# A change to a kernel

A Trainium2 kernel in Tile. Each change is traced through the code before it is run; then its result is given, and at the end why.

## The inputs

From the reference program:

~~~python
D_MODEL = 1024
BATCH = 1
SEQ = 256
DEPTH = 2
N_MIXERS = 2
N_META = 16
D_FF = 2816
CONV_WIDTH = 3
HEAD_DIM = 64
V_DIM = 2 * HEAD_DIM
N_HEADS = D_MODEL // (2 * HEAD_DIM)
ROT_DIM = HEAD_DIM // 4
ROPE_THETA = 500000.0
Q_BLOCK = 128
FRONT_PAD = Q_BLOCK - N_META
N_CONV_LAYERS = (DEPTH + N_MIXERS - 1) // N_MIXERS
N_ATTN_LAYERS = DEPTH // N_MIXERS
NORM_EPS = 1e-6
SUBLN_EPS = 1e-5
NEG_INF = -1e30
DEPTH_2 = 1
HEAD_DIM_2 = 128
DSA_HEADS = 4
MOBA_HEADS = 4
IDX_HEADS = 8
IDX_DIM = 64
DSA_TOPK_MAX = 256
MOBA_BLOCK = 256
MOBA_TOPK = 3
D_FF_2 = -(-8 * D_MODEL // 768) * 256
ROPE_THETA_2 = 10000.0
EPS = 1e-6
NEG = -1e30
DSA_Q_BLOCK = 128
MOBA_Q_BLOCK = 32
DSA_W = DSA_HEADS * HEAD_DIM_2
MOBA_W = MOBA_HEADS * HEAD_DIM_2
IN_SIZES = (DSA_W, DSA_W, DSA_W, IDX_HEADS * IDX_DIM, IDX_DIM, IDX_HEADS,
            MOBA_W, MOBA_W, MOBA_W, D_MODEL, D_MODEL)
IN_W = sum(IN_SIZES)
N_MOD = 6
_drawn_inputs = setup_inputs
def setup_inputs(seed=0):
    out = dict(first_inputs(seed))
    for name, value in second_inputs(seed + 1).items():
        if name != "x":
            out[name + "_2"] = value
    return out
def setup_inputs(seed=0):
    import zlib
    import numpy as np
    out = dict(_drawn_inputs(seed))
    spreads = {}
    factors = {'attn_subln_g': 4.648,
     'ln_ffn2': 3.121,
     'b_mod_2': 3.16,
     'g_mix_norm_2': 8.0,
     'g_ffn_norm_2': 6.875,
     'g_q_dsa_2': 8.0,
     'g_k_dsa_2': 8.0,
     'g_q_moba_2': 8.0,
     'g_k_moba_2': 8.0}
    for name, (base, spread) in spreads.items():
        noise = np.random.default_rng([zlib.crc32(name.encode()), seed]).standard_normal(out[name].shape)
        drawn = base * np.exp(spread * noise) if base else spread * noise
        out[name] = __import__('jax').numpy.asarray(drawn.astype(out[name].dtype))
    for name, factor in factors.items():
        out[name] = (out[name] * factor).astype(out[name].dtype)
    return out
~~~

## The kernel

This version passes the check below. Parts that the changes do not touch are left out, as marked.

~~~python
import math
from contextlib import ExitStack
import numpy as np
import concourse.bass as bass
import concourse.tile as tile
from concourse import mybir
from concourse._compat import with_exitstack
F32 = mybir.dt.float32
F32R = mybir.dt.float32r
BF = mybir.dt.bfloat16
AF = mybir.ActivationFunctionType
ALU = mybir.AluOpType
AX = mybir.AxisListType
D = 1024
DT = D // 128
SEQ = 256
META = 16
TOK = SEQ + META
DFF = 2816
FT = DFF // 128
HEADS = 8
EPS = 1e-6
SUB_EPS = 1e-5
LAMBDA_INIT = 0.8 - 0.6 * math.exp(-0.3 * 1)
NEG = -1e30
TAKEN = -3e38
TOPK = 64
IDX_SCALE = (8 ** -0.5) * (64 ** -0.5)
LOOK = 3
RAW = 4
COLS = {}
# ... lines 32 to 38 left out
NCOLS = _n
def a_order(kind):
    ncols, kts, first = A_STAGES[kind]
    tiles = []
    c = 0
    g = first
    while c < ncols:
        n = min(g, ncols - c)
        kt = kts[c % len(kts)]
        tiles += [(c + i, k) for k in range(kt) for i in range(n)]
        c += n
        g = 1
    return tiles
def a_depth(kind, c):
    kts = A_STAGES[kind][1]
    return kts[c % len(kts)]
A_STAGES = {
# ... lines 56 to 65 left out
SEQUENCE = [
# ... lines 67 to 70 left out
B_UNITS = 14
def stage_units(kind):
    if kind == "b2":
        return B_UNITS + 1
    return len(a_order(kind)) // 16
STD_UNITS = sum(stage_units(k) for k, _ in SEQUENCE) - 1
@with_exitstack
def block_kernel(ctx, tc, a, out):
    nc = tc.nc
    V, S, G, P = nc.vector, nc.scalar, nc.gpsimd, nc.tensor
    const = ctx.enter_context(tc.tile_pool(name="const", bufs=1))
    wp = ctx.enter_context(tc.tile_pool(name="wp", bufs=LOOK + 1))
    big = ctx.enter_context(tc.tile_pool(name="big", bufs=1))
    sc = ctx.enter_context(tc.tile_pool(name="sc", bufs=2))
    sm = ctx.enter_context(tc.tile_pool(name="sm", bufs=4))
    pp = ctx.enter_context(tc.tile_pool(name="pp", bufs=8, space=bass.MemoryType.PSUM))
    ctx.enter_context(tc.manual_schedule())
    def bank(name="bank"):
        return pp.tile([128, 512], F32, tag="ps", name=name)
    cols = const.tile([128, NCOLS], F32, name="cols")
    ident = const.tile([128, 128], F32, name="ident")
    identb = const.tile([128, 128], BF, name="identb")
    ones = const.tile([128, 1], F32, name="ones")
    half = const.tile([128, 4], F32, name="half")
    tri = const.tile([128, 128], F32, name="tri")
    trib = const.tile([128, 128], BF, name="trib")
    h = const.tile([128, DT, TOK], F32, name="h")
    modT = const.tile([128, 48], F32, name="modT")
    lamc = const.tile([128, 1], F32, name="lamc")
    post = const.tile([128, 2, 3, DT], F32, name="post")
    def col(name, j=0, n=1):
        o = COLS[name][0]
        return cols[:, o + j:o + j + n]
# ... lines 104 to 109 left out
    for kind, _ in SEQUENCE:
# ... lines 111 to 123 left out
    whi, wlo = {}, {}
    macc = {}
    csil = const.tile([128, DT], F32, name="csil")
    def push_dma(to=None):
        while st["dma"] < len(loads) and st["dma"] < st["use"] + RAW:
            i = st["dma"]
            kind, _, src = loads[i]
            r = wp.tile([128, 2048], F32, tag="raw", name="raw", bufs=RAW)
# ... lines 132 to 144 left out
    seq = [0]
    def later(d, fn):
        seq[0] += 1
        pending.append((st["slot"] + d, seq[0], fn))
    def mod_finish(j):
        acc = macc.pop(j)
        def go():
            p = bank("pmod")
            for i in range(2):
                P.transpose(p[:, i * 128:(i + 1) * 128], acc[:, 0, i * 128:(i + 1) * 128], ident)
            for i in range(2):
                S.activation(p[:, i * 128:(i + 1) * 128], p[:, i * 128:(i + 1) * 128], AF.Copy,
                             accum_out=modT[:, 2 * j + i:2 * j + i + 1])
            G.tensor_tensor(modT[:, 2 * j:2 * j + 2], modT[:, 2 * j:2 * j + 2], col("bmod", 2 * j, 2), op=ALU.add)
        G.tensor_tensor(acc[:, 0], acc[:, 0], acc[:, 1], op=ALU.add)
        later(24, go)
    def low():
        if st["lo"] is not None:
            f, st["lo"] = st["lo"], None
            f()
    def advance():
        del raws[st["use"]]
        st["use"] += 1
        st["part"] = 0
        push_dma()
    def split_part(limit):
# ... lines 171 to 173 left out
        kind, uu, _ = loads[st["use"]]
# ... lines 175 to 178 left out
        if kind == "m":
            if part == 0:
                macc[uu] = sc.tile([128, 2, 256], F32, tag="macc", name="macc")
# ... lines 182 to 195 left out
        if part == 0:
            whi[uu] = wp.tile([128, 2048], F32R, tag="whi", name="whi")
            wlo[uu] = wp.tile([128, 2048], F32R, tag="wlo", name="wlo")
# ... lines 199 to 203 left out
        def go():
            V.tensor_tensor(lo[:, s], r[:, s], hi[:, s], op=ALU.subtract)
            if last:
                advance()
# ... lines 208 to 211 left out
    def pump(limit):
        while split_part(limit):
            pass
    def slot(quiet=False):
        st["slot"] += 1
        g = st["slot"]
        due = sorted(p for p in pending if p[0] <= g)
        for p in due:
            pending.remove(p)
            p[2]()
        if quiet or g % 4:
            return
        uu, off = divmod(g, 16)
        nxt = loads[st["use"]] if st["use"] < len(loads) else None
        if off in (4, 12):
            if not (nxt and nxt[0] == "m"):
                split_part(uu + LOOK)
        elif nxt and (nxt[0] == "m" or nxt[1] < uu + LOOK):
            split_part(uu + LOOK)
    def flush():
        while pending:
            pending.sort()
            pending.pop(0)[2]()
    def ready(uu):
        while st["use"] < len(loads) and (loads[st["use"]][0] == "m" or loads[st["use"]][1] <= uu):
            if loads[st["use"]][0] == "m" and uu in whi:
                break
            split_part(uu)
    def mm3(p, wh, wl, xh, xl, first, last):
        P.matmul(p, lhsT=wh, rhs=xh, start=first, stop=False)
        P.matmul(p, lhsT=wh, rhs=xl, start=False, stop=False)
        P.matmul(p, lhsT=wl, rhs=xh, start=False, stop=last)
    def stage_a(si, xh, xl, n_of, done, tail=None):
        kind, _ = SEQUENCE[si]
# ... lines 246 to 248 left out
        for i, (c, k) in enumerate(order):
            kt = a_depth(kind, c)
            uu, j = base + i // 16, i % 16
            if j == 0:
                ready(uu)
            if k == 0:
                ps[c] = bank("col")
            h_, l_, n = n_of(c, k, xh, xl)
            s = slice(j * 128, (j + 1) * 128)
            mm3(ps[c][:, :n], whi[uu][:, s], wlo[uu][:, s], h_, l_, k == 0, k == kt - 1)
            if j == 15:
                del whi[uu], wlo[uu]
            if k == kt - 1:
                done(c, ps.pop(c))
            if tail is not None and i == len(order) - 4:
                tail()
            slot(quiet=tail is not None and i >= len(order) - 3)
    OFFS = {TOK: ((0, 0, 16), (16, 16, 128), (144, 144, 128)), SEQ: ((0, 0, 128), (128, 128, 128))}
    def col_sums(p, t, T, first, last):
        for j, (o, _, _) in enumerate(OFFS[T]):
            P.matmul(p[:, j:j + 1], lhsT=t[:, o:o + 128], rhs=ones, start=first and j == 0,
                     stop=last and j == len(OFFS[T]) - 1, skip_group_check=True)
    def stat_fin(p, T, scale, eps):
        n = len(OFFS[T])
        v = sm.tile([128, 4], F32, tag="stv", name="stv")
        V.tensor_scalar(v[:, :n], p[:, :n], scale, eps, op0=ALU.mult, op1=ALU.add)
        r = sm.tile([128, 4], F32, tag="str", name="str")
        G.tensor_tensor(r[:, :n], v[:, :n], half[:, :n], op=ALU.pow)
        return r
    def stat_cols(parts, T, scale, eps):
        p = bank("pst")
        for i, t in enumerate(parts):
            col_sums(p, t, T, i == 0, i == len(parts) - 1)
        return stat_fin(p, T, scale, eps)
    def stat_bcast(r, T):
        p = bank("pbc")
        for j, (_, d, _) in enumerate(OFFS[T]):
            P.transpose(p[:, d:d + 128], r[:, j:j + 1].to_broadcast([128, 128]), ident)
        return p
    def split_xk(xh, xl, hv, k, gname):
        S.activation(xh[:, k], hv[:, k], AF.Copy, scale=col(gname, k))
        V.scalar_tensor_tensor(xl[:, k], hv[:, k], col(gname, k), xh[:, k], op0=ALU.mult, op1=ALU.subtract)
    def square_into(acc, hv, k, T, eng):
        if k == 0:
            S.activation(acc[:, :T], hv[:, 0], AF.Square)
        else:
            q = sc.tile([128, TOK], F32, tag="sq", name="sq", bufs=3)
            S.activation(q[:, :T], hv[:, k], AF.Square)
            eng.tensor_tensor(acc[:, :T], acc[:, :T], q[:, :T], op=ALU.add)
    def new_acc():
        return sc.tile([128, TOK], F32, tag="acc", name="acc")
    def postnorm_evac(T, pcol):
        fg = big.tile([128, DT, T], F32, tag="fg", name="fg")
        acc = new_acc()
        X = {}
        def done(c, p):
            if c == 0:
                S.activation(acc[:, :T], p[:, :T], AF.Square)
            else:
                q = sc.tile([128, TOK], F32, tag="sq", name="sq", bufs=3)
                S.activation(q[:, :T], p[:, :T], AF.Square)
                if c == DT - 1:
                    X["q"] = q
                    V.tensor_scalar(fg[:, c], p[:, :T], pcol(c), None, op0=ALU.mult)
                    return
                later(2, lambda: V.tensor_tensor(acc[:, :T], acc[:, :T], q[:, :T], op=ALU.add))
            S.activation(fg[:, c], p[:, :T], AF.Copy, scale=pcol(c))
        def tail():
            X["p"] = bank("pst")
            col_sums(X["p"], acc, T, True, False)
        def finish(hv, gname, need_r2=False):
            flush()
            col_sums(X["p"], X["q"], T, False, True)
            r = stat_fin(X["p"], T, 1.0 / D, EPS)
            pb = stat_bcast(r, T)
            rs = sc.tile([128, TOK], F32, tag="rs", name="rs", bufs=1)
            V.tensor_tensor(fg[:, 0], fg[:, 0], pb[:, :T], op=ALU.mult)
            S.activation(rs[:, :T], pb[:, :T], AF.Copy)
            xh = big.tile([128, DT, T], F32R, tag="xh", name="xh") if gname else None
            xl = big.tile([128, DT, T], F32R, tag="xl", name="xl") if gname else None
            nd = 3
            for k in range(nd, DT):
                G.tensor_tensor(fg[:, k], fg[:, k], rs[:, :T], op=ALU.mult)
            a2 = new_acc() if gname else None
            sq = []
            def hi(k):
                if gname:
                    S.activation(xh[:, k], hv[:, k], AF.Copy, scale=col(gname, k))
            def lo(k):
                if gname:
                    V.scalar_tensor_tensor(xl[:, k], hv[:, k], col(gname, k), xh[:, k], op0=ALU.mult,
                                           op1=ALU.subtract)
            def square(k):
                if gname:
                    square_into(a2, hv, k, T, G)
                else:
                    q = sc.tile([128, TOK], F32, tag="sq", name="sq", bufs=3)
                    S.activation(q[:, :T], hv[:, k], AF.Square)
                    col_sums(X["p2"], q, T, k == 0, k == DT - 1)
            if not gname:
                X["p2"] = bank("pst")
            for k in range(DT):
                if 0 < k < nd:
                    V.tensor_tensor(fg[:, k], fg[:, k], rs[:, :T], op=ALU.mult)
                V.tensor_tensor(hv[:, k], hv[:, k], fg[:, k], op=ALU.add)
                hi(k)
                if k >= 1:
                    lo(k - 1)
                    if k >= 2:
                        square(k - 2)
            lo(DT - 1)
            square(DT - 2)
            square(DT - 1)
            if not gname:
                return X["p2"]
            return xh, xl, deferred(a2, T, need_r2)
        return done, tail, finish
    def deferred(acc, T, need_r2=False):
        R = {}
        def go():
            R["col"] = stat_cols([acc], T, 1.0 / D, EPS)
        def go2():
            p = stat_bcast(R["col"], T)
            b = sc.tile([128, TOK], F32, tag="rb", name="rb", bufs=1)
            S.activation(b[:, :T], p[:, :T], AF.Copy)
            R["b"] = b
            if need_r2:
                b2 = sc.tile([128, TOK], F32, tag="rb2", name="rb2", bufs=1)
                V.tensor_tensor(b2[:, :T], b[:, :T], b[:, :T], op=ALU.mult)
                R["b2"] = b2
        later(24, go)
        later(29, go2)
        return R
    def plain(T):
        return lambda c, k, xh, xl: (xh[:, k], xl[:, k], T)
    def split_out(dh, dl, z, scale=None):
        if scale is None:
            S.activation(dh, z, AF.Copy)
            V.tensor_tensor(dl, z, dh, op=ALU.subtract)
        else:
            S.activation(dh, z, AF.Copy, scale=scale)
            V.scalar_tensor_tensor(dl, z, scale, dh, op0=ALU.mult, op1=ALU.subtract)
    def ffn(si, xh, xl, T, R, done2, tail2=None):
        with tc.tile_pool(name="ffn", bufs=1) as fp:
            ah = fp.tile([128, FT, TOK], F32R, name="ah")
            al = fp.tile([128, FT, TOK], F32R, name="al")
            ffn_body(si, xh, xl, T, R, done2, tail2, ah, al)
    def ffn_body(si, xh, xl, T, R, done2, tail2, ah, al):
        keep = {}
        def done(c, p):
# ... lines 399 to 403 left out
            s = sc.tile([128, TOK], F32, tag="sg", name="sg")
            u_ = sc.tile([128, TOK], F32, tag="us", name="us")
            if R is not None:
                g_ = sc.tile([128, TOK], F32, tag="gs", name="gs")
                V.tensor_tensor(g_[:, :T], pg[:, :T], R["b"][:, :T], op=ALU.mult)
                S.activation(s[:, :T], g_[:, :T], AF.Silu)
                V.tensor_tensor(u_[:, :T], pu[:, :T], R["b"][:, :T], op=ALU.mult)
            else:
                S.activation(s[:, :T], pg[:, :T], AF.Silu)
            def e1():
                V.tensor_tensor(u_[:, :T], s[:, :T], u_[:, :T] if R is not None else pu[:, :T], op=ALU.mult)
                S.activation(ah[:, m, :T], u_[:, :T], AF.Copy)
            def e2():
                V.tensor_tensor(al[:, m, :T], u_[:, :T], ah[:, m, :T], op=ALU.subtract)
            later(2, e1)
            later(5, e2)
        stage_a(si, xh, xl, plain(T), done)
        stage_a(si + 1, ah, al, lambda c, k, xh_, xl_: (xh_[:, k, :T], xl_[:, k, :T], T), done2, tail2)
    push_dma()
    G.memset(half, -0.5)
    G.memset(ones, 1.0)
    S.activation(csil, col("c", 0, DT), AF.Silu)
    nc.gpsimd.dma_start(ident, a["ident"])
    nc.gpsimd.dma_start(tri, a["tri"])
    xh = big.tile([128, DT, TOK], F32R, tag="xh", name="xh")
    xl = big.tile([128, DT, TOK], F32R, tag="xl", name="xl")
    for k in range(DT):
        split_xk(xh, xl, h, k, "f100")
        if k < 4:
            split_part(0)
    a0 = new_acc()
    for k in range(DT):
        square_into(a0, h, k, TOK, G)
        if k % 2:
            split_part(1)
    R = deferred(a0, TOK)
    G.tensor_copy(identb, ident)
    G.tensor_copy(trib, tri)
    for l in range(2):
        for i, p_ in enumerate(("f1", "mx", "f2")):
            G.tensor_scalar(post[:, l, i], col(f"{p_}{l}1", 0, DT), 1.0 if p_ == "mx" else 0.5, None, op0=ALU.mult)
    def pcol(l, i):
        return lambda c: post[:, l, i, c:c + 1]
    done, tail, finish = postnorm_evac(TOK, pcol(0, 0))
    ffn(0, xh, xl, TOK, R, done, tail)
    xh, xl, R = finish(h, "mx00", need_r2=True)
    mp = ctx.enter_context(ExitStack())
    mx = mp.enter_context(tc.tile_pool(name="conv", bufs=1))
    z2 = mx.tile([128, 2, DT, TOK], F32R, name="z2")
    zh, zl = z2[:, 0], z2[:, 1]
    keep = {}
    def conv_done(c, p):
# ... lines 456 to 460 left out
        t = sc.tile([128, TOK], F32, tag="gs", name="cv")
        uu_ = sc.tile([128, TOK], F32, tag="us", name="uu")
        y = sc.tile([128, TOK], F32, tag="sg", name="yy")
        b = sc.tile([128, TOK], F32, tag="pn", name="bb", bufs=3)
        V.tensor_tensor(t, pc_[:, :TOK], R["b2"], op=ALU.mult)
        V.tensor_tensor(uu_, px_[:, :TOK], t, op=ALU.mult)
        S.activation(y, uu_, AF.Copy, scale=col("cw2", m))
        V.tensor_tensor(b, pb_[:, :TOK], R["b"], op=ALU.mult)
        later(2, lambda: conv2(m, y, uu_, b))
    def conv2(m, y, uu_, b):
        V.scalar_tensor_tensor(y[:, 1:], uu_[:, :TOK - 1], col("cw1", m), y[:, 1:], op0=ALU.mult, op1=ALU.add)
        V.scalar_tensor_tensor(y[:, 2:], uu_[:, :TOK - 2], col("cw0", m), y[:, 2:], op0=ALU.mult, op1=ALU.add)
        V.tensor_tensor(y, b, y, op=ALU.mult)
        S.activation(zh[:, m], y, AF.Copy)
        later(2, lambda: V.tensor_tensor(zl[:, m], y, zh[:, m], op=ALU.subtract))
# ... lines 476 to 479 left out
    xh, xl, R = finish(h, "f200")
    done, tail, finish = postnorm_evac(TOK, pcol(0, 2))
    ffn(4, xh, xl, TOK, R, done, tail)
    xh, xl, R = finish(h, "f110")
    done, tail, finish = postnorm_evac(TOK, pcol(1, 0))
    ffn(6, xh, xl, TOK, R, done, tail)
    xh, xl, R = finish(h, "mx10")
    mp = ctx.enter_context(ExitStack())
    mx = mp.enter_context(tc.tile_pool(name="attn", bufs=1))
    at2 = mp.enter_context(tc.tile_pool(name="attn2", bufs=2))
    tabs = mx.tile([128, 6, TOK], F32, name="tabs")
    rot, rr = tabs[:, 0:2], tabs[:, 2:6]
    nc.gpsimd.dma_start(rot, a["rot"])
    lrow = mx.tile([128, 256], F32, name="lrow")
    nc.gpsimd.dma_start(lrow, bass.AP(tensor=a["lam"].tensor, offset=a["lam"].offset, ap=[[0, 128], [1, 256]]))
    subg = const.tile([128, 1], F32, name="subg")
    z3 = mx.tile([128, 2, DT, SEQ], F32R, name="z3")
    zh, zl = z3[:, 0], z3[:, 1]
    def attn_consts():
        t = at2.tile([128, 64], F32, tag="l64", name="l64")
        l2 = sm.tile([128, 4], F32, tag="l2", name="l2")
# ... lines 501 to 508 left out
        for i in range(2):
            V.tensor_tensor(rr[:, i], rot[:, i], R["b"], op=ALU.mult)
            V.tensor_scalar(rr[:, 2 + i], rr[:, i], 0.125, None, op0=ALU.mult)
    later(30, attn_consts)
    SHUF = [(i + 8) if i < 8 else (i - 8) if i < 16 else i for i in range(32)]
    def head(hd, pq, pk, pv):
        X = {}
        def rope(p, lo, hi, ti, name):
            n = hi - lo
            s = sc.tile([128, TOK], F32, tag="sg", name="rs")
            V.stream_shuffle(s[:, :n], p[:, :n], SHUF)
            t = at2.tile([128, TOK], F32, tag=name, name=name)
            V.tensor_tensor(t[:, :n], p[:, :n], rr[:, ti, lo:hi], op=ALU.mult)
            V.tensor_tensor(s[:, :n], s[:, :n], rr[:, ti + 1, lo:hi], op=ALU.mult)
            V.tensor_tensor(t[:, :n], t[:, :n], s[:, :n], op=ALU.add)
            return t
        def s_q():
            X["q"] = rope(pq, META, TOK, 2, "aq")
        def s_k():
            X["k"] = rope(pk, 0, TOK, 0, "ak")
        def s_v():
            vr = sc.tile([128, TOK], F32, tag="gs", name="vr")
            S.activation(vr, pv[:, :TOK], AF.Copy)
            X["vr"] = vr
        def s_vt():
            p = bank("pvt")
            for j, (o, _, _) in enumerate(OFFS[TOK]):
                P.transpose(p[:, j * 128:(j + 1) * 128], X["vr"][:, o:o + 128], ident)
            vt = at2.tile([128, 3, 128], F32, tag="vt", name="vt")
            S.activation(vt[:16, 0], p[:16, 0:128], AF.Copy, scale=R["col"][:16, 0:1])
            for j in (1, 2):
                S.activation(vt[:, j], p[:, j * 128:(j + 1) * 128], AF.Copy, scale=R["col"][:, j:j + 1])
            X["vt"] = vt
        def score(p, o, c, qt):
            nk = META + 128 * (qt + 1)
            P.matmul(p[:, o:o + nk], lhsT=X["q"][64 * c:64 * c + 64, qt * 128:(qt + 1) * 128],
                     rhs=X["k"][64 * c:64 * c + 64, 0:nk], start=True, stop=False)
            P.matmul(p[:, o + nk - 128:o + nk], lhsT=identb, rhs=trib, start=False, stop=True)
        def s_sc(c):
            p = bank("psc")
            score(p, 0, c, 0)
            score(p, 144, c, 1)
            if c == 0:
                X["mx"] = sm.tile([128, 4], F32, tag="mx", name="mx")
                X["sum"] = sm.tile([128, 4], F32, tag="sum", name="sum")
                X["e"] = at2.tile([128, 2, 144 + 272], F32, tag="ee", name="ee")
            for qt, s in ((0, slice(0, 144)), (1, slice(144, 416))):
                j = 2 * qt + c
                V.tensor_reduce(X["mx"][:, j:j + 1], p[:, s], axis=AX.X, op=ALU.max, negate=True)
                S.activation(X["e"][:, c, s], p[:, s], AF.Exp, bias=X["mx"][:, j:j + 1],
                             accum_out=X["sum"][:, j:j + 1])
        def s_a():
            r = sm.tile([128, 4], F32, tag="rcp", name="rcp")
            V.reciprocal(r, X["sum"])
            rl = sm.tile([128, 2], F32, tag="rcl", name="rcl")
            V.tensor_scalar(rl, r[:, 1:4:2], lamc, None, op0=ALU.mult)
            e = X["e"]
            for qt, s in ((0, slice(0, 144)), (1, slice(144, 416))):
                V.tensor_scalar(e[:, 1, s], e[:, 1, s], rl[:, qt:qt + 1], None, op0=ALU.mult)
                V.scalar_tensor_tensor(e[:, 0, s], e[:, 0, s], r[:, 2 * qt:2 * qt + 1], e[:, 1, s],
                                       op0=ALU.mult, op1=ALU.add)
        def s_at():
            e = X["e"]
            pm, pk_ = bank("patm"), bank("patk")
            P.transpose(pm[:, 0:128], e[:, 0, 0:128], ident)
            P.transpose(pm[:, 128:256], e[:, 0, 144:272], ident)
            P.transpose(pk_[:, 0:128], e[:, 0, 16:144], ident)
            P.transpose(pk_[:, 128:256], e[:, 0, 160:288], ident)
            P.transpose(pk_[:, 256:384], e[:, 0, 288:416], ident)
            am = at2.tile([16, 256], F32, tag="am", name="am")
            at = at2.tile([128, 384], F32, tag="at", name="at")
            S.activation(am, pm[:16, 0:256], AF.Copy)
            S.activation(at, pk_[:, 0:384], AF.Copy)
            X["am"], X["at"] = am, at
        def s_pv():
            am, at, vt = X["am"], X["at"], X["vt"]
            p = bank("ppv")
            P.matmul(p[:, 0:128], lhsT=am[:, 0:128], rhs=vt[:16, 0], start=True, stop=False)
            P.matmul(p[:, 0:128], lhsT=at[:, 0:128], rhs=vt[:, 1], start=False, stop=True)
            P.matmul(p[:, 128:256], lhsT=am[:, 128:256], rhs=vt[:16, 0], start=True, stop=False)
            P.matmul(p[:, 128:256], lhsT=at[:, 128:256], rhs=vt[:, 1], start=False, stop=False)
            P.matmul(p[:, 128:256], lhsT=at[:, 256:384], rhs=vt[:, 2], start=False, stop=True)
            q = sc.tile([128, TOK], F32, tag="sq", name="sq", bufs=3)
            ss = sm.tile([128, 2], F32, tag="ss", name="ss")
            for j in range(2):
                S.activation(q[:, 0:128], p[:, j * 128:(j + 1) * 128], AF.Square, accum_out=ss[:, j:j + 1])
            v_ = sm.tile([128, 2], F32, tag="ssv", name="ssv")
            V.tensor_scalar(v_, ss, 1.0 / 128, SUB_EPS, op0=ALU.mult, op1=ALU.add)
            r = sm.tile([128, 2], F32, tag="ssr", name="ssr")
            G.tensor_tensor(r, v_, half[:, 0:2], op=ALU.pow)
            o = at2.tile([128, 256], F32, tag="os", name="os")
            for j in range(2):
                S.activation(o[:, j * 128:(j + 1) * 128], p[:, j * 128:(j + 1) * 128], AF.Copy,
                             scale=r[:, j:j + 1])
            X["o"] = o
        def s_ot():
            p = bank("pot")
            for j in range(2):
                P.transpose(p[:, j * 128:(j + 1) * 128], X["o"][:, j * 128:(j + 1) * 128], ident)
            split_out(zh[:, hd], zl[:, hd], p[:, :256], scale=subg)
        for d, f in ((1, s_v), (1, s_q), (1, s_k), (6, s_vt), (10, lambda: s_sc(0)), (12, lambda: s_sc(1)),
                     (20, s_a), (26, s_at), (33, s_pv), (41, s_ot)):
            later(d, f)
    keep2 = {}
    def qkv_done(c, p):
        keep2[c] = p
        hd = c // 3
        if c % 3 == 2:
            head(hd, *(keep2.pop(3 * hd + i) for i in range(3)))
    def qkv_n(c, k, xh_, xl_):
        if c % 3 == 0:
            return xh_[:, k, META:], xl_[:, k, META:], SEQ
        return xh_[:, k], xl_[:, k], TOK
    stage_a(8, xh, xl, qkv_n, qkv_done)
# ... lines 623 to 626 left out
    xh, xl, R = finish(hx, "f210")
# ... lines 628 to 630 left out
    def mod(i, k=0, n=1):
        return modT[:, 8 * i + k:8 * i + k + n]
    gsc = const.tile([128, 2, DT], F32, name="gsc")
    for i, (m, g) in enumerate(((1, "gm"), (4, "gf"))):
        V.scalar_tensor_tensor(gsc[:, i], mod(m, 0, DT), 1.0, col(g, 0, DT), op0=ALU.add, op1=ALU.mult)
    def modnorm(i, pst):
        r = stat_fin(pst, SEQ, 1.0 / D, EPS)
        pb = stat_bcast(r, SEQ)
        rs = sc.tile([128, TOK], F32, tag="rs", name="rs", bufs=1)
        xh = big.tile([128, DT, SEQ], F32R, tag="xh", name="xh")
        xl = big.tile([128, DT, SEQ], F32R, tag="xl", name="xl")
        t = big.tile([128, DT, SEQ], F32, tag="fg", name="xn")
        V.tensor_tensor(t[:, 0], hx[:, 0], pb[:, :SEQ], op=ALU.mult)
        S.activation(rs[:, :SEQ], pb[:, :SEQ], AF.Copy)
        for k in range(3, DT):
            G.tensor_tensor(t[:, k], hx[:, k], rs[:, :SEQ], op=ALU.mult)
        def lo(k):
            V.tensor_tensor(xl[:, k], t[:, k], xh[:, k], op=ALU.subtract)
        for k in range(DT):
            if 0 < k < 3:
                V.tensor_tensor(t[:, k], hx[:, k], rs[:, :SEQ], op=ALU.mult)
            V.tensor_scalar(t[:, k], t[:, k], gsc[:, i, k:k + 1], mod(3 * i, k), op0=ALU.mult, op1=ALU.add)
            S.activation(xh[:, k], t[:, k], AF.Copy)
            if k:
                lo(k - 1)
        lo(DT - 1)
        return xh, xl
    xh, xl = modnorm(0, pst2)
    mp = ctx.enter_context(ExitStack())
    mx = mp.enter_context(tc.tile_pool(name="b2", bufs=1))
    sp = ctx.enter_context(ExitStack())
    at2 = sp.enter_context(tc.tile_pool(name="b2s", bufs=2))
    pre = mx.tile([128, 8, 128], F32, tag="bra", name="pre")
    rot2 = pre[:, 0:4].rearrange("p (f c) d -> p f c d", f=2)
    grow = pre[:, 4:8]
    roti = mx.tile([128, 2, 2, 64], F32, name="roti")
    kiT = mx.tile([128, SEQ], F32, name="kiT")
    wi = mx.tile([128, 2, 8], F32, name="wi")
    nc.gpsimd.dma_start(rot2, a["rot2"])
    nc.gpsimd.dma_start(roti, a["roti"])
    nc.gpsimd.dma_start(grow, a["grow"])
    rg = big.tile([128, 4, 2, 2, 128], F32, tag="fg", name="rg")
    def b_consts():
        for i in range(4):
            if i in (0, 2):
                V.tensor_scalar(grow[:, i], grow[:, i], 128 ** -0.5, None, op0=ALU.mult)
            for c in range(2):
                V.tensor_tensor(rg[:, i, 0, c], rot2[:, 0, c], grow[:, i], op=ALU.mult)
                for hf in range(2):
                    V.tensor_tensor(rg[:, i, 1, c, 64 * hf:64 * hf + 64], rot2[:, 1, c, 64 * hf:64 * hf + 64],
                                    grow[:, i, 64 * (1 - hf):64 * (2 - hf)], op=ALU.mult)
    later(20, b_consts)
    qiT = mx.tile([128, 4, SEQ], F32, name="qiT")
    msk = mx.tile([128, 2, 256], BF, name="msk")
    o2 = mx.tile([128, 2, 8, SEQ], F32R, name="o2")
    oh, ol = o2[:, 0], o2[:, 1]
    def idx_rope(dst, src, nh, c):
        n = nh * 64
        ck = roti[:, 0, c][:, None, :].to_broadcast([128, nh, 64])
        t = sc.tile([128, 256], F32, tag="gs", name="it")
        V.tensor_tensor(t[:, :n].rearrange("p (h d) -> p h d", d=64), src.rearrange("p (h d) -> p h d", d=64), ck,
                        op=ALU.mult)
        s4 = src.rearrange("p (h f d) -> p h f d", f=2, d=32)
        t2 = sc.tile([128, 256], F32, tag="us", name="it2")
        d4 = t2[:, :n].rearrange("p (h f d) -> p h f d", f=2, d=32)
        for f in range(2):
            sk = roti[:, 1, c, 32 * f:32 * f + 32][:, None, :].to_broadcast([128, nh, 32])
            V.tensor_tensor(d4[:, :, f], s4[:, :, 1 - f], sk, op=ALU.mult)
        V.tensor_tensor(dst, t[:, :n], t2[:, :n], op=ALU.add)
    def qi_done(uq, c, p):
        t = at2.tile([128, 256], F32, tag="os", name="qr")
        idx_rope(t, p[:, 0:256], 4, c)
        def tr():
            q = bank("pqi")
            for j in range(2):
                P.transpose(q[:, j * 128:(j + 1) * 128], t[:, j * 128:(j + 1) * 128], ident)
            S.activation(qiT[:, 2 * uq:2 * uq + 2, c * 128:(c + 1) * 128],
                         q[:, 0:256].rearrange("p (j t) -> p j t", j=2), AF.Copy)
        later(6, tr)
    def ki_done(c, p):
        t = sc.tile([128, 2, 64], F32, tag="pn", name="kr", bufs=3)
        idx_rope(t[:, 0], p[:, 0:64], 1, c)
        V.tensor_scalar(wi[:, c], p[:, 64:72], IDX_SCALE, None, op0=ALU.mult)
        G.tensor_copy(t[:, 1], t[:, 0])
        def tr():
            q = bank("pki")
            P.transpose(q[:, 0:128], t.rearrange("p a d -> p (a d)"), ident)
            S.activation(kiT[:, c * 128:(c + 1) * 128], q[:, 0:128], AF.Copy)
        later(6, tr)
        later(12 + 6 * c, lambda: idx_scores(c))
    accs = {}
    def idx_scores(c):
        n = 128 * (c + 1)
        acc = sc.tile([128, TOK], F32, tag=("rb", "rb2")[c], name="iacc", bufs=1)
        accs[c] = acc
        def pair(j):
            for b in range(2):
                p = bank("pix")
                P.matmul(p[:, 0:n], lhsT=qiT[64 * b:64 * b + 64, j, c * 128:(c + 1) * 128],
                         rhs=kiT[64 * b:64 * b + 64, 0:n], start=True, stop=True)
                r = sc.tile([128, TOK], F32, tag="sq", name="ir", bufs=3)
                S.activation(r[:, :n], p[:, :n], AF.Relu)
                w = wi[:, c, 2 * j + b:2 * j + b + 1]
                if j == 0 and b == 0:
                    V.tensor_scalar(acc[:, :n], r[:, :n], w, None, op0=ALU.mult)
                else:
                    V.scalar_tensor_tensor(acc[:, :n], r[:, :n], w, acc[:, :n], op0=ALU.mult, op1=ALU.add)
        for j in range(4):
            later(1 + 3 * j + c, lambda j=j: pair(j))
        later(14 + 3 * c, lambda: topk(c))
    def topk(c):
        n = 128 * (c + 1)
        acc = accs.pop(c)
        V.tensor_tensor(acc[:, n - 128:n], acc[:, n - 128:n], tri, op=ALU.add)
        w = [sc.tile([128, TOK], F32, tag="sg", name="tk") for _ in range(2)]
        m8 = sm.tile([128, 8], F32, tag="m8", name="m8")
        state = {"cur": acc}
        def rnd(i):
            cur = state["cur"]
            V.max(m8, cur[:, :n])
            nxt = w[i % 2]
            V.match_replace(nxt[:, :n], m8, cur[:, :n], TAKEN)
            state["cur"] = nxt
        def last():
            cur = state["cur"]
            t = sc.tile([128, TOK], F32, tag="sq", name="tm", bufs=3)
            V.tensor_scalar(t[:, :n], cur[:, :n], -2.5e38, NEG, op0=ALU.is_gt, op1=ALU.mult)
            if c == 1:
                V.tensor_copy(msk[:, c, 0:128], t[:, 0:128])
            V.tensor_tensor(msk[:, c, n - 128:n], t[:, n - 128:n], tri, op=ALU.add)
        for i in range(TOPK // 8):
            later(1 + 2 * i, lambda i=i: rnd(i))
        later(1 + TOPK // 4, last)
    def qk_done(gi, dst, c, p):
        q = sc.tile([128, TOK], F32, tag="sq", name="sq", bufs=3)
        ss = sm.tile([128, 2], F32, tag="ss", name="ss")
        for j in range(2):
            S.activation(q[:, 0:128], p[:, j * 128:(j + 1) * 128], AF.Square, accum_out=ss[:, j:j + 1])
        v_ = sm.tile([128, 2], F32, tag="ssv", name="ssv")
        V.tensor_scalar(v_, ss, 1.0 / 128, EPS, op0=ALU.mult, op1=ALU.add)
        r = sm.tile([128, 2], F32, tag="ssr", name="ssr")
        G.tensor_tensor(r, v_, half[:, 0:2], op=ALU.pow)
        def ro():
            t = sc.tile([128, 256], F32, tag="gs", name="qn")
            for j in range(2):
                S.activation(t[:, j * 128:(j + 1) * 128], p[:, j * 128:(j + 1) * 128], AF.Copy, scale=r[:, j:j + 1])
            o = at2.tile([128, 256], F32, tag="os", name="qo")
            t2 = sc.tile([128, 256], F32, tag="us", name="qt2")
            ck = rg[:, gi, 0, c][:, None, :].to_broadcast([128, 2, 128])
            V.tensor_tensor(o.rearrange("p (h d) -> p h d", d=128), t.rearrange("p (h d) -> p h d", d=128), ck,
                            op=ALU.mult)
            s4 = t.rearrange("p (h f d) -> p h f d", f=2, d=64)
            d4 = t2.rearrange("p (h f d) -> p h f d", f=2, d=64)
            for f in range(2):
                sk = rg[:, gi, 1, c, 64 * f:64 * f + 64][:, None, :].to_broadcast([128, 2, 64])
                V.tensor_tensor(d4[:, :, f], s4[:, :, 1 - f], sk, op=ALU.mult)
            V.tensor_tensor(o, o, t2, op=ALU.add)
            def tr():
                pt = bank("pqt")
                for j in range(2):
                    P.transpose(pt[:, j * 128:(j + 1) * 128], o[:, j * 128:(j + 1) * 128], ident)
                S.activation(dst[:, :, c * 128:(c + 1) * 128], pt[:, 0:256].rearrange("p (j t) -> p j t", j=2),
                             AF.Copy)
            later(5, tr)
        later(4, ro)
    def b_head(hd, q, k, v, dsa):
        X = {}
        def s_sc():
            p = bank("pbs")
            for c in range(2):
                o, n = 128 * c, 128 * (c + 1)
                if dsa:
                    P.matmul(p[:, o:o + n], lhsT=identb, rhs=msk[:, c, 0:n], start=True, stop=False)
                    P.matmul(p[:, o:o + n], lhsT=q[:, c * 128:(c + 1) * 128], rhs=k[:, 0:n], start=False, stop=True)
                else:
                    P.matmul(p[:, o:o + n], lhsT=q[:, c * 128:(c + 1) * 128], rhs=k[:, 0:n], start=True, stop=False)
                    P.matmul(p[:, o + n - 128:o + n], lhsT=identb, rhs=trib, start=False, stop=True)
            mx = sm.tile([128, 2], F32, tag="mx", name="mx2")
            su = sm.tile([128, 2], F32, tag="sum", name="su2")
            e = at2.tile([128, 384], F32, tag="at", name="e2")
            for c, s in ((0, slice(0, 128)), (1, slice(128, 384))):
                V.tensor_reduce(mx[:, c:c + 1], p[:, s], axis=AX.X, op=ALU.max, negate=True)
                S.activation(e[:, s], p[:, s], AF.Exp, bias=mx[:, c:c + 1], accum_out=su[:, c:c + 1])
            X["e"], X["su"] = e, su
        def s_n():
            e = X["e"]
            r = sm.tile([128, 2], F32, tag="rcp", name="rc2")
            V.reciprocal(r, X["su"])
            for c, s in ((0, slice(0, 128)), (1, slice(128, 384))):
                V.tensor_scalar(e[:, s], e[:, s], r[:, c:c + 1], None, op0=ALU.mult)
        def s_t():
            p = bank("pbt")
            for j in range(3):
                P.transpose(p[:, j * 128:(j + 1) * 128], X["e"][:, j * 128:(j + 1) * 128], ident)
            t = at2.tile([128, 384], F32, tag="ee", name="et2")
            S.activation(t, p[:, 0:384], AF.Copy)
            X["t"] = t
        def s_pv():
            p = bank("pbo")
            P.matmul(p[:, 0:256], lhsT=v[:, 0], rhs=X["t"][:, 0:256], start=True, stop=False)
            P.matmul(p[:, 128:256], lhsT=v[:, 1], rhs=X["t"][:, 256:384], start=False, stop=True)
            split_out(oh[:, hd], ol[:, hd], p[:, 0:256])
        return s_sc, s_n, s_t, s_pv
    def run_head(d, steps):
        for off, f in zip((0, 5, 8, 12), steps):
            later(d + off, f)
    base = stage_base[12]
    BU = ["qi", "qi", "ki"] + [n + str(i) for b in "ab" for i in range(2) for n in ("k", "q", "v")]
    assert len(BU) == B_UNITS + 1
    XT = {}
    def b_done(bu, c, p):
        n = BU[bu]
        if n == "qi":
            qi_done(bu, c, p)
        elif n == "ki":
            ki_done(c, p)
        else:
            br = 0 if bu < 9 else 1
            if n[0] in "kq":
                key = (n[0], bu)
                if c == 0:
                    XT[key] = at2.tile([128, 2, SEQ], F32, tag=n[0] + "T", name=n[0] + "T")
                qk_done(2 * br + (n[0] == "k"), XT[key], c, p)
            else:
                if c == 0:
                    XT["v", bu] = at2.tile([128, 2, 2, 128], F32, tag="vT", name="vT")
                v = XT["v", bu]
                S.activation(v[:, :, c], p[:, 0:256].rearrange("p (h d) -> p h d", h=2), AF.Copy)
                if c == 1:
                    k_, q_ = XT["k", bu - 2], XT["q", bu - 1]
                    hp = (bu - 3) // 3
                    for i in range(2):
                        wait = 10 if br else 14
                        steps = b_head(2 * hp + i, q_[:, i], k_[:, i], v[:, i], br == 0)
                        run_head(wait + 6 * i, steps)
    for bu in range(B_UNITS + 1):
        uu = base + bu
        if bu == 1:
            continue
        if bu == 0:
            ps = {(b, c): bank("bcol") for b in range(2) for c in range(2)}
            for k in range(DT):
                if k % 4 == 0:
                    ready(uu + k // 4)
                wu = uu + k // 4
                for b in range(2):
                    s = slice(((k % 4) * 2 + b) * 256, ((k % 4) * 2 + b + 1) * 256)
                    for c in range(2):
                        t = slice(c * 128, (c + 1) * 128)
                        p = ps[b, c][:, 0:256]
                        P.matmul(p, lhsT=xh[:, k, t], rhs=whi[wu][:, s], start=k == 0, stop=False)
                        P.matmul(p, lhsT=xh[:, k, t], rhs=wlo[wu][:, s], start=False, stop=False)
                        P.matmul(p, lhsT=xl[:, k, t], rhs=whi[wu][:, s], start=False, stop=k == DT - 1)
                        if k == DT - 1:
                            b_done(b, c, ps[b, c])
                        slot()
            continue
        ready(uu)
        w = 72 if bu == 2 else 256
        for c in range(2):
            t = slice(c * 128, (c + 1) * 128)
            p = bank("bcol")
            for k in range(DT):
                s = slice(k * w, (k + 1) * w)
                P.matmul(p[:, :w], lhsT=xh[:, k, t], rhs=whi[uu][:, s], start=k == 0, stop=False)
                P.matmul(p[:, :w], lhsT=xh[:, k, t], rhs=wlo[uu][:, s], start=False, stop=False)
                P.matmul(p[:, :w], lhsT=xl[:, k, t], rhs=whi[uu][:, s], start=False, stop=k == DT - 1)
                if k == DT - 1:
                    b_done(bu, c, p)
                slot()
    bra = mx.tile([128, DT, SEQ], F32, tag="bra", name="bra")
    def bra_done(c, p):
        S.activation(bra[:, c], p[:, :SEQ], AF.Copy)
    stage_a(13, oh, ol, plain(SEQ), bra_done)
    flush()
    sp.close()
    mg = mp.enter_context(tc.tile_pool(name="merge", bufs=1))
    mh = mg.tile([128, DT, SEQ], F32R, name="mh")
    ml = mg.tile([128, DT, SEQ], F32R, name="ml")
    keep3 = {}
    def merge_done(c, p):
        j, i = divmod(c, 3)
        if i < 2:
            t = sc.tile([128, TOK], F32, tag=("gs", "us")[i], name="bt")
# ... lines 915 to 923 left out
    def merge_n(c, k, xh_, xl_):
        if c % 3 == 2:
            return oh[:, 4 + k], ol[:, 4 + k], SEQ
        return xh_[:, k], xl_[:, k], SEQ
    stage_a(14, xh, xl, merge_n, merge_done)
    acc2 = new_acc()
    Y = {}
    def out2_done(c, p):
        V.scalar_tensor_tensor(hx[:, c], p[:, :SEQ], mod(2, c), hx[:, c], op0=ALU.mult, op1=ALU.add)
        if c < DT - 1:
            later(1, lambda: square_into(acc2, hx, c, SEQ, G))
        else:
            Y["q"] = sc.tile([128, TOK], F32, tag="sq", name="sq", bufs=3)
            S.activation(Y["q"][:, :SEQ], hx[:, c], AF.Square)
    def out2_tail():
        Y["p"] = bank("pst")
        col_sums(Y["p"], acc2, SEQ, True, False)
    stage_a(15, mh, ml, plain(SEQ), out2_done, out2_tail)
    mp.close()
    flush()
    col_sums(Y["p"], Y["q"], SEQ, False, True)
    xh, xl = modnorm(1, Y["p"])
    def fin(c, p):
        o = sc.tile([128, TOK], F32, tag="pn", name="fo", bufs=3)
        V.scalar_tensor_tensor(o[:, :SEQ], p[:, :SEQ], mod(5, c), hx[:, c], op0=ALU.mult, op1=ALU.add)
        nc.sync.dma_start(out[c], o[:, :SEQ])
    ffn(16, xh, xl, SEQ, None, fin)
    flush()
def _tiles(w):
    k, n = w.shape
    return w.reshape(k // 128, 128, n // 128, 128)
def _pack(kind, cols):
    t = np.stack([cols[c][k] for c, k in a_order(kind)])
    return np.ascontiguousarray(t.reshape(-1, 16, 128, 128).transpose(0, 2, 1, 3)).reshape(-1, 128, 2048)
def _col_list(w):
    t = _tiles(w)
    return [t[:, :, c, :] for c in range(t.shape[2])]
def _interleave(*ws):
    ls = [_col_list(w) for w in ws]
    return [l[i] for i in range(len(ls[0])) for l in ls]
def _b_unit(w):
    return np.ascontiguousarray(w.reshape(DT, 128, w.shape[1]).transpose(1, 0, 2)).reshape(128, -1)
def _rope(n, dim, theta):
    inv = np.float32(theta) ** (-np.arange(0, dim, 2, dtype=np.float32) / np.float32(dim))
    ang = np.arange(n, dtype=np.float32)[:, None] * inv.astype(np.float32)[None, :]
    return np.cos(ang).astype(np.float32), np.sin(ang).astype(np.float32)
def _arrays(i):
    A = {}
    h = np.concatenate([i["meta_tokens"], i["x"][0]], axis=0)
    A["hT"] = np.ascontiguousarray(h.T.reshape(DT, 128, TOK).transpose(1, 0, 2))
    def vec(v):
        return v.reshape(-1, 128).T
# ... lines 976 to 986 left out
    A["lam"] = np.ascontiguousarray(i["attn_lambda"][0].reshape(1, 256))
    A["ident"] = np.eye(128, dtype=np.float32)
    r = np.arange(128)
    A["tri"] = np.where(r[None, :] <= r[:, None], np.float32(0), np.float32(NEG)).astype(np.float32)
# ... lines 991 to 999 left out
    def table(dim):
        c_, s_ = _rope(SEQ, dim, 10000.0)
        t = np.stack([np.concatenate([c_, c_], 1), np.concatenate([-s_, s_], 1)])
        return np.ascontiguousarray(t.reshape(2, 2, 128, dim).transpose(2, 0, 1, 3))
    A["rot2"] = table(128)
    A["roti"] = table(64)
    g = np.stack([i[n][0] for n in ("g_q_dsa_2", "g_k_dsa_2", "g_q_moba_2", "g_k_moba_2")])
# ... lines 1007 to 1011 left out
    def gu(w):
        return _pack("gu", _interleave(w[:, :DFF], w[:, DFF:]))
    def ffn(w1, w2_):
        return [gu(w1), _pack("down", _col_list(w2_))]
# ... lines 1016 to 1018 left out
    bu = [qi]
# ... lines 1020 to 1023 left out
    W = []
# ... lines 1025 to 1042 left out
def kernel(**inputs):
# ... lines 1044 to 1047 left out
    aps = {n[3:]: nc.dram_tensor(n, v.shape, mybir.dt.from_np(v.dtype), kind="ExternalInput").ap()
           for n, v in arrays.items()}
    out = nc.dram_tensor("out_dram", (DT, 128, SEQ), F32, kind="ExternalOutput").ap()
# ... lines 1051 to 1056 left out
~~~

## The check

Each version is built for the chip and then run in the instruction-level simulator with its race detector on. The run must end, and the outputs must be finite and agree with the reference within bounds. A version can fail by a data race, a semaphore race, a deadlock, NaN or inf, wrong values, a read of memory that it has not written, or a refusal by the build. The simulator fills memory that was never written with NaN and refuses most reads of bytes that still belong to an earlier tile. Tile gives a tile its slot at its first write; tiles of one tag take their slots in the order in which the code first writes them, while other ready work may be reordered; a deadlock over slots is found when the kernel is built.

## Change 1, to the kernel above

~~~diff
--- before.py
+++ after.py
@@ -329,8 +329,7 @@
             nd = 3
             for k in range(nd, DT):
                 G.tensor_tensor(fg[:, k], fg[:, k], rs[:, :T], op=ALU.mult)
-            a2 = new_acc() if gname else None
-            sq = []
+            a2 = new_acc()
             def hi(k):
                 if gname:
                     S.activation(xh[:, k], hv[:, k], AF.Copy, scale=col(gname, k))
@@ -342,9 +341,14 @@
                 if gname:
                     square_into(a2, hv, k, T, G)
                 else:
+                    if k < 5:
+                        square_into(a2, hv, k, T, V)
+                        return
+                    if k == 5:
+                        col_sums(X["p2"], a2, T, True, False)
                     q = sc.tile([128, TOK], F32, tag="sq", name="sq", bufs=3)
                     S.activation(q[:, :T], hv[:, k], AF.Square)
-                    col_sums(X["p2"], q, T, k == 0, k == DT - 1)
+                    col_sums(X["p2"], q, T, False, k == DT - 1)
             if not gname:
                 X["p2"] = bank("pst")
             for k in range(DT):
@@ -606,8 +610,8 @@
             for j in range(2):
                 P.transpose(p[:, j * 128:(j + 1) * 128], X["o"][:, j * 128:(j + 1) * 128], ident)
             split_out(zh[:, hd], zl[:, hd], p[:, :256], scale=subg)
-        for d, f in ((1, s_v), (1, s_q), (1, s_k), (6, s_vt), (10, lambda: s_sc(0)), (12, lambda: s_sc(1)),
-                     (20, s_a), (26, s_at), (33, s_pv), (41, s_ot)):
+        when = (1, 1, 1, 6, 10, 12, 20, 30, 37, 46) if hd < HEADS - 1 else (1, 1, 1, 5, 9, 10, 16, 24, 30, 38)
+        for d, f in zip(when, (s_v, s_q, s_k, s_vt, lambda: s_sc(0), lambda: s_sc(1), s_a, s_at, s_pv, s_ot)):
             later(d, f)
     keep2 = {}
     def qkv_done(c, p):
@@ -670,16 +674,14 @@
     nc.gpsimd.dma_start(roti, a["roti"])
     nc.gpsimd.dma_start(grow, a["grow"])
     rg = big.tile([128, 4, 2, 2, 128], F32, tag="fg", name="rg")
-    def b_consts():
-        for i in range(4):
-            if i in (0, 2):
-                V.tensor_scalar(grow[:, i], grow[:, i], 128 ** -0.5, None, op0=ALU.mult)
-            for c in range(2):
-                V.tensor_tensor(rg[:, i, 0, c], rot2[:, 0, c], grow[:, i], op=ALU.mult)
-                for hf in range(2):
-                    V.tensor_tensor(rg[:, i, 1, c, 64 * hf:64 * hf + 64], rot2[:, 1, c, 64 * hf:64 * hf + 64],
-                                    grow[:, i, 64 * (1 - hf):64 * (2 - hf)], op=ALU.mult)
-    later(20, b_consts)
+    for i in range(4):
+        if i in (0, 2):
+            G.tensor_scalar(grow[:, i], grow[:, i], 128 ** -0.5, None, op0=ALU.mult)
+        G.tensor_tensor(rg[:, i, 0], rot2[:, 0], grow[:, i][:, None, :].to_broadcast([128, 2, 128]), op=ALU.mult)
+        for hf in range(2):
+            o = slice(64 * hf, 64 * hf + 64)
+            G.tensor_tensor(rg[:, i, 1, :, o], rot2[:, 1, :, o],
+                            grow[:, i, 64 * (1 - hf):64 * (2 - hf)][:, None, :].to_broadcast([128, 2, 64]), op=ALU.mult)
     qiT = mx.tile([128, 4, SEQ], F32, name="qiT")
     msk = mx.tile([128, 2, 256], BF, name="msk")
     o2 = mx.tile([128, 2, 8, SEQ], F32R, name="o2")
@@ -707,7 +709,17 @@
             S.activation(qiT[:, 2 * uq:2 * uq + 2, c * 128:(c + 1) * 128],
                          q[:, 0:256].rearrange("p (j t) -> p j t", j=2), AF.Copy)
         later(6, tr)
-    def ki_done(c, p):
+    def ki_done(p):
+        r = sc.tile([128, TOK], F32, tag="gs", name="kw")
+        S.activation(r[:72, :SEQ], p[:72, :SEQ], AF.Copy)
+        def tr():
+            q = bank("pkw")
+            for c in range(2):
+                P.transpose(q[:, c * 128:c * 128 + 72], r[:72, c * 128:(c + 1) * 128], ident[:72, :72])
+            for c in range(2):
+                ki_rope(c, q[:, c * 128:c * 128 + 72])
+        later(3, tr)
+    def ki_rope(c, p):
         t = sc.tile([128, 2, 64], F32, tag="pn", name="kr", bufs=3)
         idx_rope(t[:, 0], p[:, 0:64], 1, c)
         V.tensor_scalar(wi[:, c], p[:, 64:72], IDX_SCALE, None, op0=ALU.mult)
@@ -742,7 +754,7 @@
         n = 128 * (c + 1)
         acc = accs.pop(c)
         V.tensor_tensor(acc[:, n - 128:n], acc[:, n - 128:n], tri, op=ALU.add)
-        w = [sc.tile([128, TOK], F32, tag="sg", name="tk") for _ in range(2)]
+        w = [sc.tile([128, TOK], F32, tag=("sg", "acc")[c], name="tk") for _ in range(2)]
         m8 = sm.tile([128, 8], F32, tag="m8", name="m8")
         state = {"cur": acc}
         def rnd(i):
@@ -842,8 +854,6 @@
         n = BU[bu]
         if n == "qi":
             qi_done(bu, c, p)
-        elif n == "ki":
-            ki_done(c, p)
         else:
             br = 0 if bu < 9 else 1
             if n[0] in "kq":
@@ -886,7 +896,17 @@
                         slot()
             continue
         ready(uu)
-        w = 72 if bu == 2 else 256
+        if bu == 2:
+            p = bank("pki")
+            for k in range(DT):
+                mm3(p[:72, :SEQ], whi[uu][:, 72 * k:72 * k + 72], wlo[uu][:, 72 * k:72 * k + 72], xh[:, k], xl[:, k],
+                    k == 0, k == DT - 1)
+                if k == DT - 1:
+                    ki_done(p)
+                slot()
+                slot()
+            continue
+        w = 256
         for c in range(2):
             t = slice(c * 128, (c + 1) * 128)
             p = bank("bcol")
~~~

### Trace

1. The hunks, in the diff's order.
 - `finish`: `a2 = new_acc()` is now made on every call. Without `gname`, squares 0 to 4 go into `a2` (tags "acc" and "sq") and `col_sums` into bank `X["p2"]` starts at k == 5.
 - `head`: the delays become `when`, with one list for heads 0 to 6 and one for head 7. Tags touched include vt, ee, am, at and os.
 - `rg`: `b_consts` becomes straight GpSimd code on `grow`, `rot2` and `rg` (tag "fg").
 - `ki_done`: it takes a transposed bank, copies it to "gs" [72, 256], transposes it back into bank "pkw", then calls `ki_rope`.
 - `topk`: `w` uses tag "sg" for c = 0 and "acc" for c = 1.
 - `b_done` loses its "ki" arm, and the unit loop gets a bu == 2 branch with `mm3` into `p[:72, :SEQ]`.

2. `finish` with no `gname`. Is the accumulation group still opened exactly once? The loop runs `square(k - 2)` for k = 2..7, giving squares 0..5, then squares 6 and 7. Square 0 writes `acc[:, :T]` by `S.activation(... Square)`. Squares 1..4 add on V. Square 5 first runs `col_sums(X["p2"], a2, T, True, False)`, where `start=first and j == 0` is true for column 0 only. Column 1 then finds its bit cleared and overwrites. The Trainium skill's PSUM page states this: the first matmul clears the bits of the whole bank, and an unset bit means overwrite. The q of k = 5, 6, 7 then add with start False, and `k == DT - 1` closes the group. The total is squares 0..4 plus 5, 6, 7, all eight. `X["p2"]` is allocated before the loop, so it exists at k = 5.

3. Tag "acc" has two buffers. Live tiles are the `acc` of `postnorm_evac`, read last in `tail`, and `a2`. The preceding `a2` was read by `stat_cols` 24 slots into an earlier stage. Two live tiles fit two buffers.

4. `head`: both `when` tuples have ten entries and the zip has ten functions, s_v to s_ot. `s_sc` is bound by lambdas with constants, so no late binding occurs. Within a head the order 1, 5, 9, 10, 16, 24, 30, 38 keeps each producer ahead of its consumer, and so does 6, 10, 12, 20, 30, 37, 46.

5. Do the longer delays overrun two-buffer tags? Heads complete every 24 slots (three columns of eight, if each is eight deep). vt lives from +6 to +37 and head h+2 writes at +54. ee lives +10 to +30 against +58. os lives +37 to +46 against +85. All fit in steady state. The grouping of the first columns sits in `A_STAGES`, which is left out. If six columns opened together, head 0 would end at item 44, head 1 at 47 and head 2 at 71. Head 2 would then write vt near 77 while head 0 reads its vt at 81.

6. Would that inversion deadlock? S would wait at head 2's vt write for PE's `s_pv` of head 0. That `s_pv` needs `am` and `at`, which S wrote at 44 + 30 = 74, ahead of the blocked write in S's queue. The PE work between them needs split weights, normally emitted units ahead. No edge back to the blocked S instruction shows. The same shape already occurs in `qi_done`: four "os" tiles are written at consecutive slots with two buffers, and their transposes come six slots later. So an acquire ahead of its release is a stall here. `split_part` is partly left out; on the printed lines no cycle forms.

7. Is `zh[:, 7]` ready for the output projection? Head 7's `s_ot` moves from +41 to +38, earlier. Head 6 moves from 41 − 24 = +17 to 46 − 24 = +22 after head 7 ends. The call of that stage is left out. If nothing flushes first, k = 7 already had to start after about 40 items, which means at least six interleaved columns, so k = 6 starts no earlier than item 36. That is after +22, and the write precedes the read.

8. `rg` on G. Shapes: `rg[:, i, 0]` is [128, 2, 128], `rot2[:, 0]` is [128, 2, 128], and the broadcast of `grow[:, i]` matches. The half slices are all [128, 2, 64]. The half swap `64 * (1 - hf)` is kept, and rows 0 and 2 are scaled before use. Every operand is SBUF, so the ban on GpSimd in PSUM is not met. `rg` takes "fg" from `modnorm`'s `t`, whose last read `lo(DT - 1)` was emitted before, and Tile orders that as well as the DMAs into `pre`. The Trainium skill's GPSIMD page warns that consecutive Pool instructions are no barrier between cores. Here each core reads only partitions it wrote itself, and Tile tracks the `grow` dependency too. The reader `ro` comes later.

9. bu == 2: `whi[uu][:, 72 * k:72 * k + 72]` is [128, 72] stationary and `xh[:, k]` is [128, 256] moving, so the output is 72 × 256 fp32, 1 KiB per partition, inside one bank. The weight bytes are those the removed w = 72 slices read, k from 0 to 7. The three products are W_hi·x_hi, W_hi·x_lo and W_lo·x_hi, the same three as before, transposed. Two `slot()` calls per k give 16 slots, as before, so unit pacing holds.

10. `ki_done`: `r[:72, :SEQ]` is written by S from exactly the 72 written partitions. `P.transpose(q[:, c*128:c*128+72], r[:72, ...128 columns], ident[:72, :72])` takes in [72, 128] with identity [72, 72] and gives out [128, 72]. V then reads `q` columns 0:72 and 128:200 only, all written. Each V instruction has one PSUM input. The second transpose clears bits, not data, so the first block survives.

11. "gs" has two buffers: `r` lives three slots, then `idx_rope` takes two more inside the same call after both transposes of `r`. Bu 3's `ro` comes later. "pn" holds two of its three. No hold crosses.

12. Timing from the start of bu 2: `ki_done` at 14, `ki_rope` at 17, kiT at 23. `idx_scores(0)` falls at 29 and `idx_scores(1)` at 35, both after kiT for both c. The qi transposes fall within the first three k. `topk(0)` is at 43 with rounds 44..58 and `last` at 60. `topk(1)` is at 52 with rounds 53..67 and `last` at 69. The two now overlap, four `w` tiles in all, two on "sg" and two on "acc", so each tag holds just two. `acc2` is first written in stage 15, long after.

13. First reader of `msk`: unit bu 5 ends near slot 63, and `s_sc` runs 14 later, at 77, after 69. `b_done` is no longer reached with bu 2, because of `continue`, so dropping its arm leaves no caller. The new outer names `o` and `hf` are shadowed by locals in every printed nested function that uses them.

14. Weighing: the riskiest new access is `msk` at slot 77 against its last write at 69, closed by `later(1 + TOPK // 4, last)` with the wait of 14. The second is the vt reuse in step 6, which can at most stall on the printed lines. The transposed ki path is shape-legal and fully written. The forecast is that the version passes, with residual doubt over the left-out stage table and splitting code.

Verdict before the run: it passes the check (chance of passing: 88 in 100).

### Result

The version passed the check.

## Why change 1 passed

A near version deadlocked:

~~~text
DeadlockException: Deadlock detected!
Tile raw_13068 (needed by I-13069, InstDMACopy from kernel.py::138) is waiting for a slot of tag 'raw' (without tag= or offset=, a tile's tag is its name) of pool 'wp' (bufs=4); all of that tag's slots are held by raw_12583, raw_12674, raw_12765, raw_12982.
Tile tk_13012 (needed by I-13023, InstMatchReplace from kernel.py::764) is waiting for a slot of tag 'sg' of pool 'sc' (bufs=2); all of that tag's slots are held by tk_12914, tk_12915.
If the tiles on a line above must be live at the same time, raise bufs= for their tag or give some of them another tag.
  line 1071, in kernel: with tile.TileContext(nc) as tc:
~~~

From that version to this one:

~~~diff
--- before.py
+++ after.py
@@ -755,5 +755,5 @@
         acc = accs.pop(c)
         V.tensor_tensor(acc[:, n - 128:n], acc[:, n - 128:n], tri, op=ALU.add)
-        w = [sc.tile([128, TOK], F32, tag="sg", name="tk") for _ in range(2)]
+        w = [sc.tile([128, TOK], F32, tag=("sg", "acc")[c], name="tk") for _ in range(2)]
         m8 = sm.tile([128, 8], F32, tag="m8", name="m8")
         state = {"cur": acc}
~~~

The most fragile place is `topk`, whose two calls now overlap. Counted from the start of unit bu == 2, `ki_done` runs at slot 14 and `ki_rope` serves both c at 17. `idx_scores` then falls at 29 and 35, and `topk` at 43 and 52. The rounds of c = 0 run from 44 to 58 with `last` at 60; those of c = 1 start at 53. Each call alternates between its two `w` tiles until `last`, so four are live at once. `tag=("sg", "acc")[c]` gives each pair its own two-buffer tag, and `acc2` needs "acc" only later.

The near version put all four on "sg". Its message names `tk_13012`, needed by the InstMatchReplace I-13023, waiting while `tk_12914` and `tk_12915` hold both slots. Those holders are c = 0's pair. Their remaining rounds and `last` are V instructions emitted after the blocked one, so V likely waits on itself. The 'raw' line is likely a consequence, since `V.tensor_tensor(lo[:, s], r[:, s], ...)` queues on V as well.

The rule, from the message and the code: where `tc.manual_schedule()` fixes an engine's order, a slot wait must not precede, on its own engine, the instructions that free the slot. The kernel before the change kept both pairs on "sg" safely: its `topk` calls fell at 33 and 50, and c = 0's `last` at 50 preceded c = 1's first round at 51.

On a chip. No chip run of this version is shown, and a pass in the simulator leaves that open.

The trace in hindsight. The forecast was right. Step 12 decided it: it found the overlap, counted four live `w` tiles and closed on two per tag, the very line the near version lacks. It did not say that sharing "sg" would deadlock because V would wait on its own later instructions. Steps 5 and 6 assumed six columns opening together, from the left-out `A_STAGES`, and `split_part` is partly left out; step 7 inferred at least six interleaved columns around a left-out stage call. The pass settles those doubts for the build and the simulator: no slot cycle over vt or os was found, and the output projection's values agreed.

To carry over. When a change moves two multi-step computations closer in time, recount when each first takes and last reads its tiles. If they overlap on a tag with too few buffers, check whether the releasing instructions sit behind the waiting one on the same engine.
